# A change to a kernel

A Trainium2 kernel in Tile. Each change is traced through the code before it is run; then its result is given, and at the end why.

## The inputs

From the reference program:

~~~python
D_MODEL = 2048
BATCH = 1
SEQ = 256
DEPTH = 1
HEAD_DIM = 128
N_HEADS_A = 6
N_HEADS_B = 6
N_HEADS_C = 4
W_A = N_HEADS_A * HEAD_DIM
W_B = N_HEADS_B * HEAD_DIM
W_C = N_HEADS_C * HEAD_DIM
Q_RANK_A = 512
KV_RANK_A = 256
N_IDX_HEADS = 16
IDX_DIM = 64
TOPK_A_MAX = 256
MOBA_BLOCK = 256
MOBA_TOPK = 3
N_MEM = 256
N_ALIBI = N_HEADS_A + N_HEADS_B
N_GROUPS = 4
EXPERTS_PER_GROUP = 8
N_EXPERTS = N_GROUPS * EXPERTS_PER_GROUP
TOPK_IN_GROUP = 2
D_EXPERT = 512
Q_BLOCK = 128
ALPHA = (2 * DEPTH) ** 0.25
BETA = (8 * DEPTH) ** -0.25
NORM_EPS = 1e-5
NEG = -1e30
kernel_name = 'hybrid_dsa_moba_mem_hmoe_deepnorm'
~~~

The reference program's inputs, by name, type and shape:

~~~text
x: float32 [1, 256, 2048]
mem: float32 [1, 256, 2048]
w_mem_kv: float32 [2048, 1024]
w_in: float32 [1, 2048, 3664]
g_cq: float32 [1, 512]
g_ckv: float32 [1, 256]
g_kidx: float32 [1, 64]
b_kidx: float32 [1, 64]
w_uq: float32 [1, 512, 768]
w_uqi: float32 [1, 512, 1024]
w_ukv: float32 [1, 256, 1536]
w_up_a: float32 [1, 768, 2048]
w_up_b: float32 [1, 768, 2048]
w_up_c: float32 [1, 512, 2048]
w_gate: float32 [1, 2048, 6144]
b_gate: float32 [1, 6144]
w_o: float32 [1, 2048, 2048]
ln1_g: float32 [1, 2048]
ln1_b: float32 [1, 2048]
w_grp: float32 [1, 2048, 4]
b_grp: float32 [1, 4]
w_rt: float32 [1, 2048, 32]
b_rt: float32 [1, 32]
w1: float32 [1, 32, 2048, 512]
w3: float32 [1, 32, 2048, 512]
w2: float32 [1, 32, 512, 2048]
ln2_g: float32 [1, 2048]
ln2_b: float32 [1, 2048]
~~~

## The kernel

This version passes the check below. Parts that the changes do not touch are left out, as marked.

~~~python
from contextlib import ExitStack
import concourse.bass as bass
import concourse.tile as tile
from concourse import mybir
from concourse.masks import make_identity
from concourse._compat import with_exitstack
F32 = mybir.dt.float32
F32R = mybir.dt.float32r
BF16 = mybir.dt.bfloat16
I32 = mybir.dt.int32
U32 = mybir.dt.uint32
AF = mybir.ActivationFunctionType
ALU = mybir.AluOpType
AX = mybir.AxisListType
PSUM = bass.MemoryType.PSUM
P = 128
D = 2048
T = 256
NKT = D // P
HD = 128
HA, HB, HC = 6, 6, 4
NIH, IDIM = 16, 64
NM = 256
TOPK = T // 4
NG, EPG = 4, 8
NE = NG * EPG
DE = 512
SLOT = 32
NQ = NE // 4
ALPHA = 2.0 ** 0.25
EPS = 1e-5
BIG = 1e30
ISC = HD ** -0.5
SLOPES = [2.0 ** (-8.0 * i / (HA + HB)) for i in range(1, HA + HB + 1)]
W2D = 2 * D
NSK = 3
HALVES = 8, 11, 15
NW, NL = 36, 40
PRE = 2 * (NSK + 1)
WOL = (3, 8, 13, 18, 23, 28, 34, 41)
XL = (1, 10, 20, 30, 39)
KW = (6, 6)
SP, LATE = 3, 3
@with_exitstack
def hybrid_trunk(ctx: ExitStack, tc: tile.TileContext, xp, xT, memT, w_mem_kv, w_in, gq, gkv, g_kidx, b_kidx,
# ... lines 46 to 48 left out
    cst = ctx.enter_context(tc.tile_pool(name="cst", bufs=1))
    keep = ctx.enter_context(tc.tile_pool(name="keep", bufs=1))
    ident = cst.tile([P, P], F32, name="ident")
    make_identity(nc, ident)
    io = cst.tile([P, SLOT + 1], F32, name="io")
    nc.gpsimd.iota(io, pattern=[[1, SLOT + 1]], base=0, channel_multiplier=0, allow_small_or_imprecise_dtypes=True)
    io32, io1 = io[:, :SLOT], io[:, 1:]
    tri = cst.tile([P, P], BF16, name="tri")
    ones = cst.tile([P, P], BF16, name="ones")
    nc.vector.memset(ones, 1.0)
    nhalf = cst.tile([P, 1], F32, name="nhalf")
    nc.vector.memset(nhalf, -0.5)
    wb = ctx.enter_context(tc.tile_pool(name="wb", bufs=1))
    stt = wb.tile([P, 6 * 512], F32, name="stt")
    ph1 = ExitStack()
    cs1 = ph1.enter_context(tc.tile_pool(name="cs1", bufs=1))
    gq_s = cs1.tile([P, 4], F32, name="gq_s")
    gkv_s = cs1.tile([P, 2], F32, name="gkv_s")
    bg_s = cs1.tile([P, 48], F32, name="bg_s")
    g1p = cst.tile([P, NKT], F32, name="g1p")
    b1p = cst.tile([P, NKT], F32, name="b1p")
    g1n = cst.tile([P, NKT], F32, name="g1n")
    b1n = cst.tile([P, NKT], F32, name="b1n")
    wgr = cs1.tile([P, NKT, NW], F32, name="wgr")
    gw_s, bw_s = (cst.tile([P, NW], F32, name=n) for n in ("gw_s", "bw_s"))
    red = cs1.tile([P, 2, NW], F32, name="red")
    onf = cs1.tile([P, 1], F32, name="onf")
    def load_consts():
        nc.sync.dma_start(gq_s, gq)
        nc.sync.dma_start(gkv_s, gkv)
        nc.sync.dma_start(gki, g_kidx.partition_broadcast(P))
        nc.sync.dma_start(bki, b_kidx.partition_broadcast(P))
        nc.sync.dma_start(bg_s, bg)
        nc.sync.dma_start(g1p, ln1_gp)
        nc.sync.dma_start(b1p, ln1_bp)
        for t, r in ((g1n, 0), (b1n, 8)):
            nc.sync.dma_start(t.rearrange("p (c j) -> p c j", c=2),
                              ln_rows[r:r + 8, :].rearrange("(c a) (b j) -> (a b) c j", c=2, j=8))
    def rsqrt_eps(pool, dst, src, scale, tag):
        t = pool.tile([P, 1], F32, name=f"re_{tag}", tag="re")
        nc.vector.tensor_scalar(t, src, scale, EPS, ALU.mult, ALU.add)
        nc.gpsimd.tensor_tensor(dst, t, nhalf, ALU.pow)
    xm = ph1.enter_context(tc.tile_pool(name="xm", bufs=4))
    wsp = ph1.enter_context(tc.tile_pool(name="wsp", bufs=3))
    wks = ExitStack()
    wk = wks.enter_context(tc.tile_pool(name="wk", bufs=2))
    k2 = ctx.enter_context(tc.tile_pool(name="k2", bufs=1, side="right"))
    slots = [k2.tile([P, W2D], F32, name=f"wk{i}") for i in range(NSK)]
    mos = ExitStack()
    g8 = mos.enter_context(tc.tile_pool(name="g8", bufs=6, side="right"))
    mo = mos.enter_context(tc.tile_pool(name="mo", bufs=4, side="right"))
    ps1 = ExitStack()
    pj = ps1.enter_context(tc.tile_pool(name="pj", bufs=4, space=PSUM))
    pa = ps1.enter_context(tc.tile_pool(name="pa", bufs=3, space=PSUM))
    class Ring:
        def __init__(self, t, o, n, w):
            self.v, self.i = [t[:, o + k * w:o + (k + 1) * w] for k in range(n)], -1
        def __call__(self):
            self.i += 1
            return self.v[self.i % len(self.v)]
# ... lines 109 to 115 left out
        def __init__(self, H, L, per):
            self.Ht, self.Lt, self.per = H, L, per
        def H(self, kt, a=0, b=T):
            return self.Ht[kt // self.per][:, kt % self.per, a:b]
        def L(self, kt, a=0, b=T):
            return self.Lt[kt // self.per][:, kt % self.per, a:b]
    def split(h, l, src):
        nc.scalar.copy(h, src)
        nc.vector.tensor_tensor(l, src, h.bitcast(F32), ALU.subtract)
    def act_tiles(pool, nm):
        ts = [pool.tile([P, 8, T], F32R, name=f"{nm}{n}", tag="a") for n in ("H0", "L0", "H1", "L1")]
        return Act(ts[0::2], ts[1::2], 8)
    stg = Ring(stt, 0, 6, 512)
    def load_part(a, src, kt, n, nm, st=None):
        if st is None:
            st = stg()[:, :n * T].rearrange("p (k t) -> p k t", t=T)
        nc.sync.dma_start(st, src[:, kt:kt + n, :])
        o = kt % 8
        split(a.Ht[kt // 8][:, o:o + n, :], a.Lt[kt // 8][:, o:o + n, :], st)
    units = []
    R = {}
    def proj(src, c0, n, act, nkt, kind, evac, last=False):
# ... lines 138 to 140 left out
        for u in range(nu):
            def ld(u=u):
                st = state["s", u] = stg()
                R["ld"] = nc.sync.dma_start(st[:, :kp * n].rearrange("p (k n) -> p k n", k=kp),
                                  src[u * kp * P:(u + 1) * kp * P, c0:c0 + n].rearrange("(k p) n -> p k n", p=P))
            def sp(u=u):
                wh, wl = (wsp.tile([P, 512], F32R, name=t, tag=t) for t in ("wh", "wl"))
                split(wh[:, :kp * n], wl[:, :kp * n], state.pop(("s", u))[:, :kp * n])
                state[u] = (wh, wl)
            def mm(u=u, cs=(0, 1)):
                if u == 0:
                    state["ps"] = [pj.tile([P, 512], F32, name=f"ps{h}", tag="ps") for h in range(2 if kind == "S" or n > 256 else 1)]
# ... lines 153 to 173 left out
            def run(u=u):
                mm(u, (0,) if last and u >= nu - 3 else (0, 1))
                if u < nu - 1:
                    return
                if not last:
                    return evac(state["ps"])
                evac(state["ps"], (0,))
                mm(u - 2, (1,))
                mm(u - 1, (1,))
                logit_step(len(WO) - 1, 0)
                mm(u, (1,))
                R["fin"] = state["ps"][1]
            units.append((ld, sp, run))
    def proj_cols(src, c0, ncols, act, nkt, kind, evac):
        for o in range(0, ncols, 512):
            n = min(512, ncols - o)
            proj(src, c0 + o, n, act, nkt, kind, lambda ps, o=o, n=n: evac(ps, o, n))
    A = {}
    A["x"] = act_tiles(xm, "x")
    xst = [mo.tile([P, 8, T], F32, name=f"xst{i}", tag="a") for i in range(2)]
    X = lambda: A["x"]
    cqL = g8.tile([P, 8, T], F32R, name="cqL", tag="g")
    ckL = g8.tile([P, 8, T], F32R, name="ckL", tag="g")
# ... lines 197 to 199 left out
    wi = wk.tile([P, 2, NIH], F32, name="wi", bufs=1)
    later = []
    def latent(ps, c, n, a, gs, nm):
        sq = t512()
        ss = wk.tile([P, 1], F32, name=f"ss_{nm}", tag="ss")
        nc.scalar.activation(sq[:, :n], ps, AF.Square, accum_out=ss)
        rs = wk.tile([P, 1], F32, name=f"rs_{nm}", tag="rs")
# ... lines 207 to 209 left out
        def rest():
            tp = pa.tile([P, 4, P], F32, name=f"tp_{nm}", tag="pa")
            kn = n // P
            for k in range(kn):
                nc.tensor.transpose(tp[:, k, :], cn[:, k * P:(k + 1) * P], ident)
            cg = t512().rearrange("p (k t) -> p k t", t=P)
            nc.vector.tensor_tensor(cg[:, :kn], tp[:, :kn], gs.unsqueeze(2).to_broadcast([P, kn, P]), ALU.mult)
            split(a.Ht[0][:, 0:kn, c * P:(c + 1) * P], a.Lt[0][:, 0:kn, c * P:(c + 1) * P], cg[:, :kn])
        later.append((10, rest))
    def ev_cq(ps):
        for c in range(2):
            latent(ps[c], c, 512, A["cq"], gq_s, f"cq{c}")
    def ev_ckv(ps):
        for c in range(2):
            st = wk.tile([P, 6], F32, name=f"kst{c}", tag="kst")
            mv = wk.tile([P, 2], F32, name=f"kmv{c}", tag="kmv")
            nc.vector.bn_stats(st, ps[c][:, 256:320])
            nc.vector.bn_aggr(mv, st)
            rs = wk.tile([P, 1], F32, name=f"krs{c}", tag="rs")
# ... lines 229 to 235 left out
            def rest(c=c, kc=kc):
                tp = pa.tile([P, 512], F32, name=f"ktp{c}", tag="pa")
                nc.tensor.transpose(tp[:, :P], kc.rearrange("p a b -> p (a b)"), ident)
                nc.scalar.copy(kiT[:, c * P:(c + 1) * P], tp[:, :P])
# ... lines 240 to 243 left out
    mkv = g8.tile([P, 8, T], F32, name="mkv", tag="g")
    mk = mkv[:, 0:4]
    mv_ = mkv[:, 4:8].rearrange("p (c a) b -> p c (a b)", c=2)
    def blk_evac(dst, scale=None):
        def ev(ps, o, n):
            for b in range(0, n // P, 2):
                d = dst(o // P + b)
                s = ps[b // 2].rearrange("p (k t) -> p k t", k=2)
                if (b // 2) % 2 == 0:
                    nc.scalar.mul(d, s, 1.0 if scale is None else scale)
                else:
                    nc.vector.tensor_scalar(d, s, 1.0 if scale is None else scale, None, ALU.mult)
        return ev
    def tok_evac(dst):
        def ev(ps, o, n):
            nc.scalar.copy(dst[:, 0, o:o + n], ps[0][:, :n])
            nc.vector.tensor_copy(dst[:, 1, o:o + n], ps[1][:, :n])
        return ev
    qct = g8.tile([P, 8, T], F32, name="qct", tag="g")
    proj_cols(w_in, 3152, 512, X, NKT, "W", blk_evac(lambda b: qct[:, b:b + 2], ISC))
    M = lambda: A["m"]
    proj(w_mem_kv, 0, 512, M, NKT, "W", lambda ps: blk_evac(lambda b: mk[:, b:b + 2])(ps, 0, 512))
    proj(w_mem_kv, 512, 512, M, NKT, "S", lambda ps: tok_evac(mv_)(ps, 0, 512))
    slots.append(keep.tile([P, W2D], F32, name="wkk"))
    qa, ka = (slots[3][:, h * D:(h + 1) * D].rearrange("p (k t) -> p k t", t=T) for h in range(2))
    va = va_[:, 0:6].rearrange("p (c a) b -> p c (a b)", c=2)
    CQ, CKV = (lambda: A["cq"]), (lambda: A["ckv"])
# ... lines 271 to 275 left out
    qb = g8.tile([P, 8, T], F32, name="qb", tag="g")
    kb = g8.tile([P, 8, T], F32, name="kb", tag="g")
# ... lines 278 to 284 left out
    def mk_vb():
        t = g8.tile([P, 8, T], F32, name="vb", tag="g")
        vbt["v"] = t[:, 0:6].rearrange("p (c a) b -> p c (a b)", c=2)
# ... lines 288 to 292 left out
    def gate_evac(ps, o, n, late):
        t = gt[o // 1024]
        for b in range(n // P):
            blk = o // P + b
            nc.scalar.activation(t[:, blk % 8, :], ps[b // 2][:, b % 2 * T:b % 2 * T + T], AF.Sigmoid if late else AF.Identity,
                                 bias=bg_s[:, blk:blk + 1])
    def gate_sigmoid(k, b):
        t = gt[k][:, 2 * b:2 * b + 2].rearrange("p k t -> p (k t)")
        nc.scalar.activation(t, t, AF.Sigmoid)
    GO = [0, 2, 4, 1, 3, 5]
# ... lines 303 to 306 left out
    O = {}
    mg = {}
    class OAct:
        def __init__(self, b0):
            self.b0 = b0
        def H(self, kt, a=0, b=T):
            return O["a"].H(self.b0 + kt, a, b)
        def L(self, kt, a=0, b=T):
            return O["a"].L(self.b0 + kt, a, b)
    def up_evac(br, s):
        def gslice(b):
            return gt[b * 2 + s // 2][:, (s % 2) * 4:(s % 2) * 4 + 4, :]
        def ev(ps):
            g = gslice(br)
            for h in range(2):
                nc.vector.tensor_tensor(g[:, 2 * h:2 * h + 2], ps[h].rearrange("p (k t) -> p k t", t=T),
                                        g[:, 2 * h:2 * h + 2], ALU.mult)
            if br:
                g0 = gslice(0)
                nc.vector.tensor_tensor(g0, g0, g, ALU.add)
                if br == 2:
                    m = mg["a"]
                    o = (s % 2) * 4
                    split(m.Ht[s // 2][:, o:o + 4, :], m.Lt[s // 2][:, o:o + 4, :], g0)
# ... lines 331 to 335 left out
    WO = [(0, 512, 0), (512, 512, 4), (1024, 512, 8), (1536, 256, 12), (1792, 256, 14)]
    def load_x(i):
        o, w, kt = WO[i]
        for c in range(2):
            nc.sync.dma_start(x1p[c][:, kt:kt + w // P], xp[c * P:(c + 1) * P, kt:kt + w // P, :])
    def wo_evac(i):
        _, w, kt = WO[i]
        nj = w // P
        def ev(ps, cs=(0, 1)):
            if i + 1 == len(WO):
                for _ in last_steps(0, ps[0]):
                    pass
                return
            for c in cs:
                residual_sum(i, c, ps[c])
            for c in cs:
                for k in range(kt, kt + nj, 2):
                    row_stats(c, k)
            for c in cs:
                later.append((2, lambda c=c: logit_step(i, c)))
        return ev
    V = tc.keep_in_program_order
    def residual_sum(i, c, ps):
        _, w, kt = WO[i]
        nj = w // P
        a = x1p[c][:, kt:kt + nj]
        return nc.vector.scalar_tensor_tensor(a, a, ALPHA, ps[:, :w].rearrange("t (p j) -> t j p", j=nj),
                                              ALU.mult, ALU.add)
    def row_stats(c, k):
        return nc.vector.bn_stats(R["st"][:, c, k // 2, :], x1p[c][:, k:k + 2].rearrange("t j p -> t (j p)"))
    def last_steps(c, ps):
        V(residual_sum(len(WO) - 1, c, ps))
        yield
        V(row_stats(c, NKT - 2))
        yield
        V(nc.vector.bn_aggr(mv1[:, c], R["st"][:, c]))
        yield
        V(nc.vector.tensor_scalar(re1[:, c:c + 1], mv1[:, c, 1:2], 1.0, EPS, ALU.mult, ALU.add))
        V(nc.gpsimd.tensor_tensor(rs1[:, c:c + 1], re1[:, c:c + 1], nhalf, ALU.pow))
        yield
        V(nc.vector.tensor_scalar(nm1[:, c:c + 1], mv1[:, c, 0:1], -1.0, None, ALU.mult))
        yield
    def logit_step(i, c):
        o, w, kt = WO[i]
        nj = w // P
        if i == 0 and c == 0:
            R["lg"] = pa.tile([P, 2, 256], F32, name="lg", tag="lg", bufs=1)
        lg = R["lg"]
        tp = pa.tile([P, 4, P], F32, name=f"xt{c}{i}", tag="pa")
# ... lines 385 to 391 left out
    for i, (o, w, _) in enumerate(WO):
        proj(w_o, o, w, lambda: mg["a"], NKT, "S", wo_evac(i), last=i == len(WO) - 1)
    n7 = len(units)
    def idx_steps(c):
        if True:
            ws = P * (c + 1)
            sc = scs[c]
            for hp in range(0, 8, 2):
                pts = [pa.tile([P, 2, T], F32, name=f"ip{c}{hp}{j}", tag="pa") for j in range(2)]
# ... lines 401 to 412 left out
            m8 = wk.tile([P, 8], F32, name=f"m8{c}", tag="m8")
# ... lines 414 to 422 left out
    def head(nm, q, k, v, ob, bias, slope):
        pT = pTr().rearrange("p (k t) -> p k t", t=T)
        for c in range(2):
            ws = T if bias is None else P * (c + 1)
            sp = pa.tile([P, 512], F32, name=f"sp{nm}{c}", tag="pa")
# ... lines 428 to 433 left out
            nm_ = wk.tile([P, 1], F32, name=f"mx{nm}{c}", tag="mx")
            nc.vector.tensor_reduce(nm_, s[:, :ws], AX.X, ALU.max, negate=True)
            p = sr() if bias is None else s
            sm = wk.tile([P, 1], F32, name=f"sm{nm}{c}", tag="sm")
            nc.scalar.activation(p[:, :ws], s[:, :ws], AF.Exp, bias=nm_, accum_out=sm)
            rc = wk.tile([P, 1], F32, name=f"rc{nm}{c}", tag="rc")
# ... lines 440 to 442 left out
            tp = pa.tile([P, 2, P], F32, name=f"pp{nm}{c}", tag="pa")
# ... lines 444 to 448 left out
        op = pa.tile([P, 512], F32, name=f"op{nm}", tag="pa")
# ... lines 450 to 456 left out
    def hsl(h):
        return slice(h * HD, (h + 1) * HD)
    def attn_A(h):
        return head(f"a{h}", qa[:, h, :], ka[:, h, :], lambda sc, h=h: va[:, sc, hsl(h)], h,
                            lambda c: R[f"da{c}"], SLOPES[2 * h])
    def attn_C(h):
        return head(f"c{h}", qct[:, h, :], mk[:, h, :], lambda sc, h=h: mv_[:, sc, hsl(h)], HA + HB + h,
                            None, None)
    def attn_B(h):
        return head(f"b{h}", qb[:, h, :], kb[:, h, :], lambda sc, h=h: vbt["v"][:, sc, hsl(h)], HA + h,
                            lambda c: dist[c], SLOPES[2 * h + 1])
# ... lines 468 to 470 left out
    def step():
        k = 0
        while k < min(2, len(fill)):
            try:
                next(fill[k])
                k += 1
            except StopIteration:
                fill.pop(k)
    def emit(lo, hi, filler=False):
        for i in range(lo, hi):
            for k, lead in ((0, 5), (1, 2)):
# ... lines 482 to 497 left out
    def keep_warm(n, tag="pa"):
        t = pa.tile([P, P], F32, name="warm", tag=tag, bufs=1 if tag == "lg" else 3)
        for _ in range(n):
            nc.tensor.matmul(t, ones, ones, start=True, stop=True)
    def load_m(q):
        if q == 0:
            A["m"] = act_tiles(mo, "m")
        load_part(A["m"], memT, 2 * q, 2, "m")
    def routers():
# ... lines 507 to 519 left out
        def sums():
            ps = pa.tile([P, 2, NW], F32, name="psr", tag="pa")
            nc.tensor.matmul(ps, onf.to_broadcast([P, P]), red, start=True, stop=True)
            nc.vector.tensor_copy(gw_s, ps[:, 0, :])
            nc.vector.tensor_tensor(bw_s, ps[:, 1, :], bw_s, ALU.add)
        later.append((6, sums))
    LAST = [(0, 1024), (1024, 512), (1536, 512)]
    class Stream:
        def __init__(self, first):
# ... lines 529 to 540 left out
            else:
                self.jobs = [(k, None) for k in u]
        def add(self, ts, once=False):
            self.free += [(t, None) for t in ts]
            if once:
                self.once |= {id(t) for t in ts}
        def ready(self):
            k, h = self.jobs[self.i]
            if k in self.slot:
                old = self.slot[k][1]
            else:
                if k[0] == "n":
                    self.free = [f for f in self.free if f[0] is not self.ln]
                if not self.free:
                    return False
                old = self.free[0][1]
            return old is None or (old, 1 if h is None else h) in self.done
        def load(self):
            if R.get("ld") is None:
                return self.load_now()
            with tc.issue_after(R["ld"].ins):
                self.load_now()
        def load_now(self):
# ... lines 564 to 581 left out
            nc.sync.dma_start(t[:, sl], src[:, sl])
        def need(self, key):
            while key not in self.slot or any(j[0] == key for j in self.jobs[self.i:self.i + 8]):
                self.load()
            return self.slot[key][0]
        def used(self, keys, h=1):
            for k in keys:
                t = self.slot[k][0]
                if (k, 0) not in self.done and id(t) not in self.once:
                    self.free.append((t, k))
                self.done |= {(k, 0), (k, h)}
            while self.i < len(self.jobs) and self.ready():
                self.load()
    main = Stream(True)
# ... lines 596 to 607 left out
    fill.extend([idx_steps(0), idx_steps(1)] + [attn_A(h) for h in range(HA)] + [attn_C(h) for h in range(HC)])
    emit(n3, n4, True)
    fill.extend([attn_B(h) for h in range(HB)])
    gu = (n5 - n4) // 6
    for n, i in enumerate(GO):
        gt[i] = g8.tile([P, 8, T], F32, name=f"g{i}", tag="g")
        for k in range(gu):
            emit(n4 + n * gu + k, n4 + n * gu + k + 1, True)
            if n == LATE and k % 2 and k // 2 < 4 * LATE:
                gate_sigmoid(GO[k // 8], k // 2 % 4)
            if n >= LATE and k % 8 == 4 and main.i < PRE:
                main.load()
            if n == 4 and k == 4:
                routers()
        if n == LATE - 1:
# ... lines 623 to 629 left out
    g16 = ctx.enter_context(tc.tile_pool(name="g16", bufs=1, side="right", reuse_waits="tile"))
    slots += [g16.tile([P, W2D], F32, name=f"wg{i}") for i in range(4)]
    wx = g16.tile([P, W2D], F32, name="wx")
    x1n = [[stt[:, o:o + 1024].rearrange("t (k p) -> t k p", p=P) for o in v] for v in ((0, 1024), (2048,))]
    x1p = [wx[:, c * D:(c + 1) * D].rearrange("t (k p) -> t k p", p=P) for c in range(2)]
    w2k = ph1.enter_context(tc.tile_pool(name="w2k", bufs=2, reuse_waits="tile"))
    cs2 = ctx.enter_context(tc.tile_pool(name="cs2", bufs=1, side="right", reuse_waits="tile"))
    mv1 = cs2.tile([P, 2, 2], F32, name="mv1")
    rs1, nm1, re1, nb1 = (cs2.tile([P, 2], F32, name=n) for n in ("rs1", "nm1", "re1", "nb1"))
    lgt = cs2.tile([P, 2, NL], F32, name="lgt")
    nc.vector.memset(lgt, -3e38)
    R["xs"] = w2k.tile([P, 4, P], F32, name="xs", bufs=1)
    R["st"] = w2k.tile([P, 2, 8, 6], F32, name="st1", bufs=1)
    main.ln = slots[-1]
    main.add(slots[NSK + 1:])
    for i in range(n6, n7):
        emit(i, i + 1)
        k = i - n6
        if k in XL:
            with tc.issue_after(R["ld"].ins):
                load_x(XL.index(k))
        if k in WOL:
            main.load()
    gl, el = lgt[:, :, NE:], lgt[:, :, :NE]
    gv, ev = (cs2.tile([P, 2, 8], F32, name=n) for n in ("gv", "ev"))
    gi = ei = cs2.tile([P, 2, 8], U32, name="ei")
    gne = cs2.tile([P, 2, NG], F32, name="gne")
    def normalise(c, s, eng):
# ... lines 658 to 664 left out
        for v, d in vd:
            if eng == "a":
                V(nc.scalar.activation(d, v, AF.Identity, scale=rs1[:, c:c + 1], bias=nb1[:, c:c + 1]))
            else:
                V(nc.gpsimd.tensor_scalar(d, v, rs1[:, c:c + 1], nb1[:, c:c + 1], ALU.mult, ALU.add))
    def route_steps(c):
        v = nc.vector
# ... lines 672 to 696 left out
        ms = [(tri, 0, c), (tri, 1, c)] + ([(ones, 0, 0), (ones, 1, 0)] if c else [])
        for n, (m, k, b) in enumerate(ms):
            nc.tensor.matmul(pp[:, c], m, o2[:, b, k], start=(n == 0), stop=(n == len(ms) - 1))
        yield
        V(v.tensor_tensor(o12[:, c], o2[:, c, 0], o2[:, c, 1], ALU.add))
# ... lines 702 to 707 left out
    pp = pa.tile([P, 2, NE], F32, name="pos", tag="pa")
# ... lines 709 to 711 left out
    keep_warm(KW[0])
    logit_step(len(WO) - 1, 1)
    for k in "ababab":
        next(steps[k])
    ph1.close()
    accp = ctx.enter_context(tc.tile_pool(name="accp", bufs=1, reuse_waits="tile"))
    acc2, yb2 = (accp.tile([P, W2D], F32, name=n) for n in ("acc", "yb"))
    main.add([acc2, yb2], True)
    rt = ctx.enter_context(tc.tile_pool(name="rt", bufs=1, reuse_waits="tile"))
    ew = ctx.enter_context(tc.tile_pool(name="ew", bufs=2, reuse_waits="tile"))
    xgp = ctx.enter_context(tc.tile_pool(name="xgp", bufs=1, reuse_waits="tile"))
    x1n[1].append(xgp.tile([P, 8, P], F32, name="x1n"))
    xg = xgp.tile([P, NKT, P], F32, name="xg")
    rows = rt.tile([32, 256], F32, name="rows")
    R["ld"] = None
    acc = [acc2[:, c * D:(c + 1) * D] for c in range(2)]
    yb, hb, tmp = (yb2[:, a:b] for a, b in ((0, D), (D, D + DE), (D + 2 * DE, D + 3 * DE)))
    hT = yb2[:, D + DE:D + 2 * DE].rearrange("p (k t) -> p k t", k=4)
    main.load()
    main.load()
    nc.sync.dma_start(rows, ln_rows)
    PS = {}
    def psum2():
        ps1.close()
        for n, b in (("py", 4), ("phh", 1), ("pm", 1)):
            PS[n] = ctx.enter_context(tc.tile_pool(name=n, bufs=b, space=PSUM, reuse_waits="tile"))
    o2 = rt.tile([P, 2, 2, NE], BF16, name="o2")
    o12 = rt.tile([P, 2, NE], BF16, name="o12")
    posm1 = rt.tile([P, 2, NE], F32, name="posm1")
    S0 = rt.tile([P, 2, 4, SLOT], F32, name="S0")
# ... lines 742 to 744 left out
    for k in "caca":
        next(steps[k])
    main.add([wx])
    main.load()
    comb = rt.tile([P, 2, NE], F32, name="comb")
    ez = rt.tile([P, 2, NL], F32, name="ez")
    gs = rt.tile([P, 2], F32, name="gs")
    es = rt.tile([P, 2], F32, name="es")
    def weights():
        for sl, m in ((slice(NE, NL), gv), (slice(0, NE), ev)):
            n = sl.stop - sl.start
            nc.vector.tensor_tensor(ez[:, :, sl], lgt[:, :, sl], m[:, :, 0:1].to_broadcast([P, 2, n]), ALU.subtract)
        nc.scalar.activation(ez, ez, AF.Exp)
        nc.vector.tensor_reduce(gs, ez[:, :, NE:], AX.X, ALU.add)
# ... lines 759 to 763 left out
        pc = pa.tile([P, 512], F32, name="cnt", tag="lg", bufs=1)
        nc.tensor.matmul(pc[:, :NE], ones, o12[:, 0], start=True, stop=False)
        nc.tensor.matmul(pc[:, :NE], ones, o12[:, 1], start=False, stop=True)
        nc.vector.tensor_reduce(mxc, pc[:, :NE], AX.X, ALU.max)
        nc.vector.tensor_scalar(thr[:, :7], io1[:, :7], float(SLOT), mxc, ALU.mult, ALU.is_lt)
        nc.vector.tensor_reduce(nrf, thr[:, :7], AX.X, ALU.add)
        nc.vector.tensor_copy(nri, nrf)
    mxc = rt.tile([P, 1], F32, name="mxc")
    thr = rt.tile([P, 8], F32, name="thr")
    nrf = rt.tile([P, 1], F32, name="nrf")
    nri = rt.tile([P, 1], I32, name="nri")
    st2 = rt.tile([P, 2, 4, 6], F32, name="st2")
    def row_bcast(ps, r):
        for k in range(2):
            nc.tensor.matmul(ps[:, k * 256:(k + 1) * 256], ident[0:32, r + k:r + k + 1].to_broadcast([32, P]), rows,
                             start=True, stop=True)
    def residual(s):
        gb, bb = (PS["py"].tile([P, 512], F32, name=f"{n}{s}", tag="yp") for n in ("gb", "bb"))
        row_bcast(gb, 2 * s)
        row_bcast(bb, 8 + 2 * s)
        for c in range(2):
            a = acc[c][:, s * 512:(s + 1) * 512]
            nc.vector.tensor_tensor(tmp.rearrange("t (p j) -> t j p", j=8),
                                    x1n[c][s // 2][:, :, 64 * (s % 2):64 * (s % 2) + 64],
                                    gb.rearrange("t (p j) -> t j p", j=8), ALU.mult)
            nc.vector.tensor_tensor(tmp, tmp, bb, ALU.add)
            nc.vector.scalar_tensor_tensor(a, tmp, ALPHA, a, ALU.mult, ALU.add)
    def stats2(c, o, w):
        for k in range(o // 512, (o + w) // 512):
            nc.vector.bn_stats(st2[:, c, k, :], acc[c][:, k * 512:(k + 1) * 512])
    def moe_round(ws, first):
        def select(q):
            nc.vector.tensor_tensor(S0, posm1[:, :, 4 * q:4 * q + 4].unsqueeze(3).to_broadcast([P, 2, 4, SLOT]),
                                    io1.unsqueeze(1).unsqueeze(1).to_broadcast([P, 2, 4, SLOT]), ALU.is_equal)
            return S0
        def gather(S, k4, gp, c, pin=lambda i: i):
            for j in range(4):
                pin(nc.tensor.matmul(gp[:, j, :], x1n[c][k4 // 2][:, 4 * (k4 % 2) + j, :], S[:, c].rearrange("p e s -> p (e s)"),
                                     start=(c == 0 and j == 0), stop=(c == 1), skip_group_check=True))
        def gathered(xg, k4, gp):
            for j in range(4):
                kt = k4 * 4 + j
                if j % 2:
                    nc.scalar.activation(xg[:, kt], gp[:, j], AF.Identity, scale=g1n[:, kt:kt + 1],
                                         bias=b1n[:, kt:kt + 1])
                else:
                    nc.vector.tensor_scalar(xg[:, kt], gp[:, j], g1n[:, kt:kt + 1], b1n[:, kt:kt + 1],
                                            ALU.mult, ALU.add)
        def scatter(q, S):
            Sc = S
            ScT = ew.tile([P, 2, P], F32, name=f"ScT{q}", tag="ScT", bufs=1)
            tp = (pa.tile([P, 2, P], F32, name="sct0", tag="pa") if first and q == 0 else
                  PS["pm"].tile([P, 2, P], F32, name=f"sct{q}", tag="lt"))
            nc.vector.tensor_tensor(Sc, S, comb[:, :, 4 * q:4 * q + 4].unsqueeze(3).to_broadcast([P, 2, 4, SLOT]),
                                    ALU.mult)
            for c in range(2):
                nc.tensor.transpose(tp[:, c, :], Sc[:, c].rearrange("p e s -> p (e s)"), ident)
            nc.scalar.copy(ScT, tp)
            return ScT
        def prepare(q):
            S = select(q)
            for k4 in range(4):
                gp = PS["pm"].tile([P, 4, P], F32, name=f"gp{q}{k4}", tag="lt" if k4 % 2 else "lg")
                for c in range(2):
                    gather(S, k4, gp, c)
                gathered(xg, k4, gp)
            return S
        def hidden(q, c, k, xg, h, j0=0, j1=8):
            keys = [(k, q, c, e) for e in range(4)]
            wt = [ws.need(x).rearrange("p (j n) -> p j n", j=8) for x in keys]
            for j in range(j0, j1):
                for e in range(4):
                    nc.tensor.matmul(h[32 * e:32 * e + 32, :], xg[:, 8 * c + j, 32 * e:32 * e + 32],
                                     wt[e][:, j, :], start=(c == 0 and j == 0), stop=(c == 1 and j == 7),
                                     skip_group_check=True)
            ws.used(keys, int(j1 == 8))
        def combine(q, o, w, yp, ScT):
            sln = slice(o, o + w)
            y = yb[:, sln]
            if (o // 512) % 2:
                nc.vector.tensor_copy(y, yp[:, :w])
            else:
                nc.scalar.copy(y, yp[:, :w])
            for c in range(2):
                cp = PS["pm"].tile([P, 512], F32, name=f"cp{q}{o}{c}", tag="lg" if c else "lt")
                nc.tensor.matmul(cp[:, :w], ScT[:, c, :], y, start=True, stop=True)
                if first and q == 0:
                    nc.vector.tensor_copy(acc[c][:, sln], cp[:, :w])
                else:
                    nc.vector.tensor_tensor(acc[c][:, sln], acc[c][:, sln], cp[:, :w], ALU.add)
        if first:
            S = S0
            g0 = [pj.tile([P, 4, P], F32, name=f"g0{k}", tag="ps") for k in range(4)]
            for k4 in range(2):
# ... lines 858 to 862 left out
        for q in range(NQ):
            if first and q == 0:
                h1, h3 = (pa.tile([P, DE], F32, name=f"h{k}0", tag="pa") for k in (1, 3))
                for k4 in range(2):
                    gather(S, k4, g0[k4], 1)
                    gathered(xg, k4, g0[k4])
                hidden(0, 0, "1", xg, h1, 0, 4)
                weights()
                for k4 in range(2, 4):
# ... lines 872 to 874 left out
                    if k4 == 2:
                        hidden(0, 0, "1", xg, h1, 4)
                hidden(0, 0, "3", xg, h3)
                hidden(0, 1, "1", xg, h1)
                hidden(0, 1, "3", xg, h3)
            else:
                S = nx
                h1 = PS["phh"].tile([P, DE], F32, name=f"h1{q}", tag="h1")
                h3 = PS["phh"].tile([P, DE], F32, name=f"h3{q}", tag="h3")
                for c in range(2):
                    hidden(q, c, "1", xg, h1)
                    hidden(q, c, "3", xg, h3)
                    if first and c == 0 and q <= 4:
                        residual(q - 1)
            ScT = scatter(q, S)
            nc.scalar.activation(hb, h1, AF.Silu)
            nc.vector.tensor_tensor(hb, hb, h3, ALU.mult)
            if first and q == 0:
                psum2()
            tp = PS["pm"].tile([P, 4, P], F32, name=f"ht{q}", tag="lt")
            for k in range(4):
                nc.tensor.transpose(tp[:, k, :], hb[:, k // 2 * 256 + k % 2:(k // 2 + 1) * 256:2], ident)
            nc.vector.tensor_copy(hT, tp)
            if q + 1 < NQ and not (first and q == 0):
                nx = prepare(q + 1)
            def yp_tile(n):
                return PS["py"].tile([P, 512], F32, name=f"yp{q}{n}", tag="yp")
            if first and q == NQ - 1:
                load_ln2()
                for n, (o, w) in enumerate(LAST):
                    yps = [yp_tile(f"{n}{i}") for i in range(w // 512)]
                    for k in range(2):
                        keys = [("n", q, k, (n, h)) for h in range(w // 512)]
                        wt = [ws.need(x).rearrange("p (e j n) -> p e j n", j=2, n=w) for x in keys]
                        ne = W2D // (2 * w)
                        for j in range(2):
                            for i, yp in enumerate(yps):
                                for e in range(4):
                                    nc.tensor.matmul(yp[32 * e:32 * e + 32, :], hT[:, 2 * k + j, 32 * e:32 * e + 32],
                                                     wt[e // ne][:, e % ne, j, i * 512:(i + 1) * 512],
                                                     start=(k + j == 0), stop=(k + j == 2), skip_group_check=True)
                        ws.used(keys)
                    for i, yp in enumerate(yps):
                        combine(q, o + 512 * i, 512, yp, ScT)
                        for c in range(2):
                            stats2(c, o + 512 * i, 512)
                continue
            yps = [yp_tile(n) for n in range(4)]
            for k in range(2):
                keys = [("2", q, k, e) for e in range(4)]
                wt = [ws.need(x).rearrange("p (j n) -> p j n", j=2) for x in keys]
                for j in range(2):
                    for n in range(4):
                        for e in range(4):
                            nc.tensor.matmul(yps[n][32 * e:32 * e + 32, :], hT[:, 2 * k + j, 32 * e:32 * e + 32],
                                             wt[e][:, j, n * 512:(n + 1) * 512], start=(k + j == 0), stop=(k + j == 2),
                                             skip_group_check=True)
                ws.used(keys)
                if first and q == 0 and k == 0:
                    nx = prepare(1)
            for n in range(4):
                combine(q, n * 512, 512, yps[n], ScT)
    ln2 = [main.ln[:, :D], main.ln[:, D:]]
    def load_ln2():
        for i, t in enumerate(ln2):
            for s in range(4):
                ps = PS["phh"].tile([P, 512], F32, name=f"l2p{i}{s}", tag="h3" if s % 2 else "h1")
                row_bcast(ps, 16 + 8 * i + 2 * s)
                nc.scalar.copy(t[:, s * 512:(s + 1) * 512], ps)
    def second_norm():
        mv2 = rt.tile([P, 2, 2], F32, name="mv2")
        re2 = rt.tile([P, 2], F32, name="re2")
        rs2 = rt.tile([P, 2], F32, name="rs2")
        nb2 = rt.tile([P, 2], F32, name="nb2")
        for c in range(2):
            nc.vector.bn_aggr(mv2[:, c], st2[:, c])
            nc.vector.tensor_scalar(re2[:, c:c + 1], mv2[:, c, 1:2], 1.0, EPS, ALU.mult, ALU.add)
            nc.gpsimd.tensor_tensor(rs2[:, c:c + 1], re2[:, c:c + 1], nhalf, ALU.pow)
            nc.vector.scalar_tensor_tensor(nb2[:, c:c + 1], mv2[:, c, 0:1], -1.0, rs2[:, c:c + 1], ALU.mult, ALU.mult)
        g2, b2 = ln2
        plan = [("B", 0), ("C", 2), ("B", 4), ("E", 6), ("B", 1), ("E", 3), ("B", 5), ("B", 7)]
        for path, i in plan:
            c, sl = i % 2, slice((i // 2) * 512, (i // 2 + 1) * 512)
            a = acc[c][:, sl]
            if path == "B":
                nc.vector.scalar_tensor_tensor(a, a, mv2[:, c, 0:1], g2[:, sl], ALU.subtract, ALU.mult)
                nc.vector.scalar_tensor_tensor(a, a, rs2[:, c:c + 1], b2[:, sl], ALU.mult, ALU.add)
            else:
                nc.scalar.activation(a, a, AF.Identity, scale=rs2[:, c:c + 1], bias=nb2[:, c:c + 1])
                (nc.gpsimd if path == "C" else nc.vector).tensor_tensor(a, a, g2[:, sl], ALU.mult)
                nc.gpsimd.tensor_tensor(a, a, b2[:, sl], ALU.add)
            nc.sync.dma_start(out[c * P:(c + 1) * P, sl], a)
    moe_round(main, True)
    nr = nc.values_load(nri[0:1, 0:1], min_val=0, max_val=7)
    with tc.If(nr > 0):
        with tc.For_i(0, nr, 1):
            nc.vector.tensor_scalar(posm1, posm1, -float(SLOT), None, ALU.add)
            more = Stream(False)
            more.add([t for t in slots if t is not main.ln] + [wx])
            moe_round(more, False)
        for c in range(2):
            stats2(c, 0, D)
    second_norm()
def layout(inp):
    import numpy as np
    a = {k: np.asarray(v) for k, v in inp.items()}
    def act(v):
        return np.ascontiguousarray(v[0].T.reshape(NKT, P, T).transpose(1, 0, 2))
    def cols(v):
        return np.ascontiguousarray(v.reshape(-1, P).T)
    def perm(v):
        v = v.reshape(D, -1)
        lo = v[:1536].reshape(3, P, 4, -1).transpose(1, 0, 2, 3).reshape(P, 12, -1)
        hi = v[1536:].reshape(2, P, 2, -1).transpose(1, 0, 2, 3).reshape(P, 4, -1)
        return np.ascontiguousarray(np.concatenate([lo, hi], axis=1))
    wgr = perm(np.concatenate([a["w_rt"][0], a["w_grp"][0]], axis=1))
    bgr = np.concatenate([a["b_rt"][0], a["b_grp"][0]])
    return [
        ("xp", perm(a["x"][0].T).transpose(2, 1, 0)), ("xT", act(a["x"])), ("memT", act(a["mem"])), ("w_mem_kv", a["w_mem_kv"]),
        ("w_in", a["w_in"][0]), ("gq", cols(a["g_cq"][0])), ("gkv", cols(a["g_ckv"][0])),
        ("g_kidx", a["g_kidx"][0]), ("b_kidx", a["b_kidx"][0]), ("w_uq", a["w_uq"][0]), ("w_uqi", a["w_uqi"][0]),
        ("w_ukv", a["w_ukv"][0]), ("w_up_a", a["w_up_a"][0]), ("w_up_b", a["w_up_b"][0]),
        ("w_up_c", a["w_up_c"][0]), ("w_gate", a["w_gate"][0]), ("bg", cols(a["b_gate"][0])), ("w_o", a["w_o"][0]),
        ("w_gr", wgr),
        ("b_gr", bgr),
        ("ln1_gp", perm(a["ln1_g"][0])[:, :, 0]), ("ln1_bp", perm(a["ln1_b"][0])[:, :, 0]), ("w1", a["w1"][0]), ("w3", a["w3"][0]),
        ("w2", a["w2"][0]),
        ("ln_rows", np.concatenate([a[k][0].reshape(8, 256) for k in ("ln1_g", "ln1_b", "ln2_g", "ln2_b")])),
    ]
_OUTS = [((T, D), 'float32')]
def kernel(**inputs):
    import numpy as _np
    import concourse.bacc as _bacc
    import concourse.tile as _tile
    from concourse import mybir as _mybir
    from concourse.bass_utils import run_bass_kernel_spmd as _run
    nc = _bacc.Bacc("TRN2", target_bir_lowering=False, num_devices=1)
    arrays, args = {}, []
    for name, a in layout(inputs):
        a = _np.ascontiguousarray(a)
        arrays[f"in_{name}_dram"] = a
        args.append(nc.dram_tensor(f"in_{name}_dram", a.shape, _mybir.dt.from_np(a.dtype), kind="ExternalInput").ap())
    for i, (shape, dtype) in enumerate(_OUTS):
        dt = _mybir.dt.from_np(_np.dtype(dtype))
        args.append(nc.dram_tensor(f"out_{i}_dram", shape, dt, kind="ExternalOutput").ap())
    with _tile.TileContext(nc) as tc:
        hybrid_trunk(tc, *args)
    r = _run(nc, [arrays], core_ids=[0])
    return r.results[0]["out_0_dram"].reshape(1, T, D)
~~~

## The check

Each version is built for the chip and then run in the instruction-level simulator with its race detector on. The run must end, and the outputs must be finite and agree with the reference within bounds. A version can fail by a data race, a semaphore race, a deadlock, NaN or inf, wrong values, a read of memory that it has not written, or a refusal by the build. The simulator fills memory that was never written with NaN and refuses most reads of bytes that still belong to an earlier tile. Tile gives a tile its slot at its first write; tiles of one tag take their slots in the order in which the code first writes them, while other ready work may be reordered; a deadlock over slots is found when the kernel is built.

## Change 1, to the kernel above

~~~diff
--- before.py
+++ after.py
@@ -718,7 +718,7 @@
     acc2, yb2 = (accp.tile([P, W2D], F32, name=n) for n in ("acc", "yb"))
     main.add([acc2, yb2], True)
     rt = ctx.enter_context(tc.tile_pool(name="rt", bufs=1, reuse_waits="tile"))
-    ew = ctx.enter_context(tc.tile_pool(name="ew", bufs=2, reuse_waits="tile"))
+    sct = rt.tile([P, 2, P], F32, name="sct")
     xgp = ctx.enter_context(tc.tile_pool(name="xgp", bufs=1, reuse_waits="tile"))
     x1n[1].append(xgp.tile([P, 8, P], F32, name="x1n"))
     xg = xgp.tile([P, NKT, P], F32, name="xg")
@@ -811,7 +811,7 @@
                                             ALU.mult, ALU.add)
         def scatter(q, S):
             Sc = S
-            ScT = ew.tile([P, 2, P], F32, name=f"ScT{q}", tag="ScT", bufs=1)
+            ScT = sct
             tp = (pa.tile([P, 2, P], F32, name="sct0", tag="pa") if first and q == 0 else
                   PS["pm"].tile([P, 2, P], F32, name=f"sct{q}", tag="lt"))
             nc.vector.tensor_tensor(Sc, S, comb[:, :, 4 * q:4 * q + 4].unsqueeze(3).to_broadcast([P, 2, 4, SLOT]),
@@ -837,10 +837,10 @@
                                      wt[e][:, j, :], start=(c == 0 and j == 0), stop=(c == 1 and j == 7),
                                      skip_group_check=True)
             ws.used(keys, int(j1 == 8))
-        def combine(q, o, w, yp, ScT):
+        def combine(q, o, w, yp, ScT, then=None):
             sln = slice(o, o + w)
             y = yb[:, sln]
-            if (o // 512) % 2:
+            if (o // 512) % 2 and then is None:
                 nc.vector.tensor_copy(y, yp[:, :w])
             else:
                 nc.scalar.copy(y, yp[:, :w])
@@ -851,6 +851,8 @@
                     nc.vector.tensor_copy(acc[c][:, sln], cp[:, :w])
                 else:
                     nc.vector.tensor_tensor(acc[c][:, sln], acc[c][:, sln], cp[:, :w], ALU.add)
+                if then:
+                    then(c)
         if first:
             S = S0
             g0 = [pj.tile([P, 4, P], F32, name=f"g0{k}", tag="ps") for k in range(4)]
@@ -900,25 +902,7 @@
             def yp_tile(n):
                 return PS["py"].tile([P, 512], F32, name=f"yp{q}{n}", tag="yp")
             if first and q == NQ - 1:
-                load_ln2()
-                for n, (o, w) in enumerate(LAST):
-                    yps = [yp_tile(f"{n}{i}") for i in range(w // 512)]
-                    for k in range(2):
-                        keys = [("n", q, k, (n, h)) for h in range(w // 512)]
-                        wt = [ws.need(x).rearrange("p (e j n) -> p e j n", j=2, n=w) for x in keys]
-                        ne = W2D // (2 * w)
-                        for j in range(2):
-                            for i, yp in enumerate(yps):
-                                for e in range(4):
-                                    nc.tensor.matmul(yp[32 * e:32 * e + 32, :], hT[:, 2 * k + j, 32 * e:32 * e + 32],
-                                                     wt[e // ne][:, e % ne, j, i * 512:(i + 1) * 512],
-                                                     start=(k + j == 0), stop=(k + j == 2), skip_group_check=True)
-                        ws.used(keys)
-                    for i, yp in enumerate(yps):
-                        combine(q, o + 512 * i, 512, yp, ScT)
-                        for c in range(2):
-                            stats2(c, o + 512 * i, 512)
-                continue
+                return last_slices(q, hT, ScT, yp_tile, combine)
             yps = [yp_tile(n) for n in range(4)]
             for k in range(2):
                 keys = [("2", q, k, e) for e in range(4)]
@@ -934,7 +918,24 @@
                     nx = prepare(1)
             for n in range(4):
                 combine(q, n * 512, 512, yps[n], ScT)
-    ln2 = [main.ln[:, :D], main.ln[:, D:]]
+    def last_slices(q, hT, ScT, yp_tile, combine):
+        wt = {k: t.rearrange("p (e j n) -> p e j n", j=2, n=LAST[k[3][0]][1])
+              for k, (t, _) in main.slot.items() if k[0] == "n"}
+        assert main.i == len(main.jobs) and len(wt) == 2 * sum(w // 512 for _, w in LAST)
+        def go(after, combine=combine):
+            for n, (o, w) in enumerate(LAST):
+                yps = [yp_tile(f"{n}{i}") for i in range(w // 512)]
+                ne = W2D // (2 * w)
+                for k in range(2):
+                    for j in range(2):
+                        for i, yp in enumerate(yps):
+                            for e in range(4):
+                                nc.tensor.matmul(yp[32 * e:32 * e + 32, :], hT[:, 2 * k + j, 32 * e:32 * e + 32],
+                                                 wt["n", q, k, (n, e // ne)][:, e % ne, j, i * 512:(i + 1) * 512],
+                                                 start=(k + j == 0), stop=(k + j == 2), skip_group_check=True)
+                for i, yp in enumerate(yps):
+                    after(o // 512 + i, lambda o=o + 512 * i, yp=yp, **kw: combine(q, o, 512, yp, ScT, **kw))
+        return go
     def load_ln2():
         for i, t in enumerate(ln2):
             for s in range(4):
@@ -942,10 +943,6 @@
                 row_bcast(ps, 16 + 8 * i + 2 * s)
                 nc.scalar.copy(t[:, s * 512:(s + 1) * 512], ps)
     def second_norm():
-        mv2 = rt.tile([P, 2, 2], F32, name="mv2")
-        re2 = rt.tile([P, 2], F32, name="re2")
-        rs2 = rt.tile([P, 2], F32, name="rs2")
-        nb2 = rt.tile([P, 2], F32, name="nb2")
         for c in range(2):
             nc.vector.bn_aggr(mv2[:, c], st2[:, c])
             nc.vector.tensor_scalar(re2[:, c:c + 1], mv2[:, c, 1:2], 1.0, EPS, ALU.mult, ALU.add)
@@ -964,9 +961,78 @@
                 (nc.gpsimd if path == "C" else nc.vector).tensor_tensor(a, a, g2[:, sl], ALU.mult)
                 nc.gpsimd.tensor_tensor(a, a, b2[:, sl], ALU.add)
             nc.sync.dma_start(out[c * P:(c + 1) * P, sl], a)
-    moe_round(main, True)
+    mv2 = rt.tile([P, 2, 2], F32, name="mv2")
+    nm2, re2, rs2, nb2 = (rt.tile([P, 2], F32, name=n) for n in ("nm2", "re2", "rs2", "nb2"))
+    dg = yb2[:, D:D + DE].rearrange("p (k t) -> p k t", t=P)
+    V2 = tc.keep_in_program_order
+    def fast_tail(go):
+        g2, b2 = ln2
+        ws = {}
+        def piece(c, i):
+            return acc[c][:, i * 512:(i + 1) * 512]
+        def prefill(c, i, t):
+            ws[c, i] = t
+            V2(nc.tensor.matmul(t, ident, b2[:, i * 512:(i + 1) * 512], start=True, stop=False))
+        def chain(c):
+            V2(nc.vector.bn_stats(st2[:, c, 3, :], piece(c, 3)))
+            V2(nc.vector.bn_aggr(mv2[:, c], st2[:, c]))
+            V2(nc.vector.tensor_scalar(re2[:, c:c + 1], mv2[:, c, 1:2], 1.0, EPS, ALU.mult, ALU.add))
+            V2(nc.gpsimd.tensor_tensor(rs2[:, c:c + 1], re2[:, c:c + 1], nhalf, ALU.pow))
+            V2(nc.vector.tensor_scalar(nm2[:, c:c + 1], mv2[:, c, 0:1], -1.0, None, ALU.mult))
+        def after(i, comb_):
+            if i < 3:
+                comb_()
+                for c in range(2):
+                    stats2(c, i * 512, 512)
+                    if (c, i) != (1, 2):
+                        nc.vector.tensor_tensor(piece(c, i), piece(c, i), g2[:, i * 512:(i + 1) * 512], ALU.mult)
+                if i == 0:
+                    prefill(0, 0, PS["phh"].tile([P, 512], F32, name="w00", tag="h1"))
+                    prefill(1, 0, PS["phh"].tile([P, 512], F32, name="w10", tag="h3"))
+                return
+            comb_(then=chain)
+        go(after)
+        for c, i in ((0, 1), (0, 2), (1, 1)):
+            prefill(c, i, PS["py"].tile([P, 512], F32, name=f"w{c}{i}", tag="yp"))
+        for c in range(2):
+            V2(nc.scalar.activation(nb2[:, c:c + 1], rs2[:, c:c + 1], AF.Identity, scale=nm2[:, c:c + 1]))
+            V2(nc.scalar.activation(dg[:, c], ident, AF.Identity, scale=nb2[:, c:c + 1]))
+            if c == 0:
+                V2(nc.scalar.activation(dg[:, 2], ident, AF.Identity, scale=rs2[:, 0:1]))
+        for c, i in ((0, 0), (0, 1), (1, 0), (0, 2), (1, 1)):
+            whole = i and c == 0
+            V2(nc.tensor.matmul(ws[c, i], dg[:, c], g2[:, i * 512:(i + 1) * 512], start=False, stop=not whole))
+            if whole:
+                V2(nc.tensor.matmul(ws[c, i], dg[:, 2], piece(c, i), start=False, stop=True))
+        def store(c, i):
+            nc.sync.dma_start(out[c * P:(c + 1) * P, i * 512:(i + 1) * 512], piece(c, i))
+        def first_op(c, i):
+            a = piece(c, i)
+            V2(nc.vector.scalar_tensor_tensor(a, a, mv2[:, c, 0:1], g2[:, i * 512:(i + 1) * 512],
+                                              ALU.subtract, ALU.mult))
+        def last_op(c, i):
+            a = piece(c, i)
+            V2(nc.vector.scalar_tensor_tensor(a, a, rs2[:, c:c + 1], ws.get((c, i), b2[:, i * 512:(i + 1) * 512]),
+                                              ALU.mult, ALU.add))
+            store(c, i)
+        first_op(0, 3)
+        first_op(1, 3)
+        last_op(0, 3)
+        last_op(0, 0)
+        first_op(1, 2)
+        last_op(1, 3)
+        for i in (1, 2):
+            V2(nc.scalar.copy(piece(0, i), ws[0, i]))
+            store(0, i)
+        last_op(1, 2)
+        last_op(1, 0)
+        last_op(1, 1)
+    ln2 = [main.ln[:, :D], main.ln[:, D:]]
+    go = moe_round(main, True)
+    load_ln2()
     nr = nc.values_load(nri[0:1, 0:1], min_val=0, max_val=7)
-    with tc.If(nr > 0):
+    with tc.If(nr > 0) as cmp:
+        go(lambda i, comb_: comb_())
         with tc.For_i(0, nr, 1):
             nc.vector.tensor_scalar(posm1, posm1, -float(SLOT), None, ALU.add)
             more = Stream(False)
@@ -974,7 +1040,9 @@
             moe_round(more, False)
         for c in range(2):
             stats2(c, 0, D)
-    second_norm()
+        second_norm()
+    with cmp.Else():
+        fast_tail(go)
 def layout(inp):
     import numpy as np
     a = {k: np.asarray(v) for k, v in inp.items()}
~~~

### Trace

1. The hunks, in order.
 - Pool `ew` goes. `sct` [P,2,128] F32 (1024 B per partition) joins `rt`, and `scatter` writes it every trip.
 - `combine` gains `then`; with it the copy of `y` goes to ScalarE, and `then(c)` runs after each `acc[c]` update.
 - The q = 7 body of `moe_round` becomes `return last_slices(...)`, which collects the "n" weight tiles from `main.slot`, asserts on their number and returns `go`. `load_ln2` moves behind `moe_round`.
 - `mv2`, `re2`, `rs2`, `nb2` move out of `second_norm`; `nm2` and the view `dg` (on `yb2[:, D:D+DE]`) are new.
 - The If now runs `go`, the rounds and `second_norm`; the Else runs `fast_tail(go)`.

2. Space: `ew` had one tag at `bufs=1`, 1024 B, and `sct` is 1024 B. `nm2` is the only new storage, 8 B plus padding. Growth is small.

3. Does one fixed `sct` lose an old value? `nc.scalar.copy(ScT, tp)` for q+1 follows the `cp` matmuls of q in program order, and `ew` with `bufs=1` gave one slot anyway. The tile is now one tensor, so write-after-read is a tracked dependency. In the If, `go` reads the q = 7 value before the loop rewrites it; in the Else nothing rewrites it.

4. Can the assert `main.i == len(main.jobs)` fire? The "n" tiles number 2·(2+1+1) = 8. The lasting slots are `wk0..2`, `wkk`, `wg0..3` and `wx`: 9, with `main.ln` = `wg3`. `acc2` and `yb2` are `once` and never return. "n" jobs drop `ln` from `free`, which leaves 8 tiles for 8 jobs. Every earlier key is passed to `used` with h = 1 by the last `hidden(7, 1, "3", ...)`, so `(old, 1)` and `(old, 0)` are both in `done`. The `while` in `used` then runs until the jobs end. Formerly `used` on "n" keys freed slots, but no job needs those. `__init__` and `load_now` are left out; that the "n" jobs come last fits the old order of use. The assert holds on what is printed.

5. Indices in `go`. n = 0: w = 1024, ne = 4096/2048 = 2, e//ne is 0,0,1,1, keys (0,0),(0,1). n = 1 and 2: w = 512, ne = 4, e//ne = 0. The view "p (e j n)" with j=2, n=w has 4096/(2w) = ne entries. `after` gets 0, 1, 2, 3 (o = 0, 512, 1024, 1536). These match the removed block.

6. The late-bound names: `last_slices`, `ln2` and `load_ln2` are defined before `go = moe_round(main, True)`, and `combine` is passed in. `yp{q}{n}` names recur between first and later rounds already.

7. Is `ln2` safe? `load_ln2` writes `main.ln`, last read as weights by earlier `hidden`/`yps` matmuls; "n" loads exclude it and `more` excludes it. Its PSUM tiles take "h1"/"h3" after `h1`, `h3` of q = 7 were read into `hb`. The tracked tile accesses order them.

8. PSUM slots in the Else. `py` has 4 banks, `phh` 2, `pm` 2. `go` writes yp tiles 70, 71, 72, 73 in four slots. w00 takes "h1" and w10 "h3", after `load_ln2`'s tiles were copied out. w01, w02, w11 are fourth-to-sixth successors and need the first three yp tiles released; those releases follow the copies to `y`, which depend on no prefill. Could the pinned order lock? The pinned PE sequence is w00, w10, w01, w02, w11, then the `dg` matmuls; chain(0) and chain(1) on DVE precede these and need only the last `cp`, whose matmuls need `pm` slots freed by unpinned adds. Each dependency points backwards in program order, so no cycle appears.

9. Accumulation bits. `prefill` uses `start=True` over all 512 columns and 128 partitions of its own bank, and the next matmuls into that bank use `start=False`. The Trainium skill (PSUM) says a `first_mm` clears the bits of its bank and quadrants, then later flag-less matmuls add where bits are set. No other group opens in these five banks in between. `stop=not whole`: `whole` is 0 for (0,0), False for c = 1, True for (0,1),(0,2); the last of these ends with the `dg[:, 2]` matmul.

10. Does the arithmetic give the norm? `ident` as lhsT gives b2 in every row. `nb2` = rs2·nm2 = −mean·rstd, from `activation(rs2, scale=nm2)`. `dg[:, c]` is diag(nb2), so its product adds nb2[t]·g2. For (0,1),(0,2), diag(rs2) times the piece already multiplied by g2 completes x·g·r − m·r·g + b. (0,0),(1,0),(1,1): the piece holds a·g2, and `last_op` forms it·rs2 + ws. (0,3),(1,3),(1,2): `first_op` forms (a−m)·g2, then ·rs2 + b2, since `ws.get` falls back to b2. `(c, i) != (1, 2)` excludes exactly the one of the first six that `first_op` takes. All eight pieces are stored once.

11. Are statistics taken before the g2 product? `stats2` comes first for i < 3 and the product is a tracked write after it. Slot 3 of `st2` is written in `chain` after the last `acc` update for that c; `bn_aggr` then has all four entries. In the If, `stats2(c, 0, D)` refills all four.

12. `dg` shares bytes with `hb`. The transposes of `hb` into `tp` come before `go`; `hT` starts at D+DE, `tmp` at D+2·DE, and `y` uses columns below D. `dg[:, 0..2]` are all written before the matmuls that read them, in the order c=0, third slice, c=1. Index 3 is never read.

13. Operand rules. `last_op` with ws takes one SBUF tensor, one PSUM tensor and a pointer scalar; the Trainium skill (PSUM) allows VectorE one PSUM tensor input. ScalarE copies PSUM to SBUF, and GpSimd touches only [P,1] SBUF in `pow`. Matmul operands are SBUF, F32, N = 512, one bank. All legal.

14. The branches. `Else` directly follows its If. `hT`, `sct`, the "n" tiles, `ln2` and `acc` are written before the branch and read in each. Tiles created in the If are consumed there, so the Else finds the pools free. How `keep_in_program_order` treats a previous pinned instruction outside the block is not printed, and no fault follows from the printed lines.

15. No step yields a fault. The riskiest access is the late `wt` read of all eight "n" tiles without `ws.need`; it is closed by the nine-slot count with `ln` removed and by the assert itself. The unseen stream code and the pinning inside a conditional leave some doubt. The forecast is a pass.

Verdict before the run: it passes the check (chance of passing: 79 in 100).

### Result

The version passed the check. It also gave the right result on a Trainium2 chip.

## Why change 1 passed

A near version deadlocked:

~~~text
DeadlockException: Deadlock detected!
Tile ScT0_12069 (needed by I-11849, BassTileLoopBlock from kernel.py::1036) is waiting for a slot of tag 'ScT' of pool 'ew' (bufs=1); all of that tag's slots are held by ScT7_11692.
If the tiles on a line above must be live at the same time, raise bufs= for their tag or give some of them another tag.
  line 1088, in kernel: with _tile.TileContext(nc) as tc:
~~~

From that version to this one:

~~~diff
--- before.py
+++ after.py
@@ -719,5 +719,5 @@
     main.add([acc2, yb2], True)
     rt = ctx.enter_context(tc.tile_pool(name="rt", bufs=1, reuse_waits="tile"))
-    ew = ctx.enter_context(tc.tile_pool(name="ew", bufs=2, reuse_waits="tile"))
+    sct = rt.tile([P, 2, P], F32, name="sct")
     xgp = ctx.enter_context(tc.tile_pool(name="xgp", bufs=1, reuse_waits="tile"))
     x1n[1].append(xgp.tile([P, 8, P], F32, name="x1n"))
@@ -812,5 +812,5 @@
         def scatter(q, S):
             Sc = S
-            ScT = ew.tile([P, 2, P], F32, name=f"ScT{q}", tag="ScT", bufs=1)
+            ScT = sct
             tp = (pa.tile([P, 2, P], F32, name="sct0", tag="pa") if first and q == 0 else
                   PS["pm"].tile([P, 2, P], F32, name=f"sct{q}", tag="lt"))
~~~

The weak point is the q = 7 value of `ScT`. The change moves its last reads out of `moe_round`: `return last_slices(q, hT, ScT, yp_tile, combine)` hands it to `go`, called in the If by `go(lambda i, comb_: comb_())` and again in the Else by `fast_tail(go)`. Between them, `For_i` holds `moe_round(more, False)`, whose `scatter` writes `ScT` again.

The near version made a new tile each trip, `ew.tile(..., tag="ScT", bufs=1)`. Its message says `ScT0_12069`, needed by the loop block I-11849, waits for the only slot, held by `ScT7_11692`. The message does not name the reader that keeps it held; a tile is released only after all its accessors, and here these are the write in `scatter` before the If and the `cp` matmuls of `go` in the If and in the Else.

`sct = rt.tile([P, 2, P], F32, name="sct")` with `ScT = sct` is one tile, so the loop requests no new slot and the rewrite is only a write-after-read dependency. No old value is lost: in the If, `go` reads before the loop, and the Else never runs the loop. Before this change the q = 7 `combine` ended before the If, so `ScT7` was free by then. The rule comes from the message and the code.

The trace in hindsight. The forecast was right, but no step found the hazard that `sct` removes. Step 3 came nearest: it settled that the value survives, yet set `sct` equal to the old tile because "`ew` with `bufs=1` gave one slot anyway"; the near version shows they differ, since a new tile must wait until the old one is released. Step 8 sought a slot lock only in PSUM.

False, step 8: "yp tiles 70, 71, 72, 73"; `yp_tile(f"{n}{i}")` gives yp700, yp701, yp710, yp720, still four. Step 8 also left out that `bn_aggr` in `chain` reads the three earlier entries of `st2`, and that its `pow` runs on GpSimd.

False in detail, step 9: `whole = i and c == 0` is 0, not False, for (1,0), since `i` is 0 there, and both (0,1) and (0,2) end with the `dg[:, 2]` matmul, not only the last. The `stop` flags are as the step needs.

Step 4's counts, nine slots less `main.ln` against 8 jobs, hold; it rested on left-out `__init__` and `load_now`. Step 14 left the pinning inside the conditional open; the build and the chip run settle that it builds and gives the right result.

To carry over. When a change defers a tile's reads into both branches of a Tile If, check whether a loop in one branch requests a new tile of the same tag: a tile with a reader traced after the loop can hold the tag's only slot.
